# A change to a kernel

A Trainium2 kernel in raw Bass. Each change is traced through the code before it is run; then its result is given, and at the end why.

## The inputs

From the reference program:

~~~python
D_MODEL = 1024
BATCH = 1
SEQ = 512
DEPTH = 1
DEC_BATCH = 8
DEC_SEQ = 4
PAST_LEN = 2048
PAGE_SIZE = 128
DN_HEADS = 8
DN_HEAD_DIM = 128
DN_WIDTH = DN_HEADS * DN_HEAD_DIM
CONV_W = 4
DN_CONV_CH = 3 * DN_WIDTH
DN_CHUNK = 64
NSA_HEADS = 16
NSA_KV_HEADS = 2
NSA_GROUP = NSA_HEADS // NSA_KV_HEADS
NSA_HEAD_DIM = 64
NSA_WIDTH = NSA_HEADS * NSA_HEAD_DIM
NSA_KV_WIDTH = NSA_KV_HEADS * NSA_HEAD_DIM
CMP_BLOCK = 32
CMP_STRIDE = 16
CMP_RATIO = CMP_BLOCK // CMP_STRIDE
SLC_BLOCK = 64
N_SELECT = 16
WINDOW = 512
Q_BLOCK = 64
N_EXPERTS = 64
TOP_K = 6
N_GROUPS = 8
TOPK_GROUPS = 4
D_EXPERT = 256
D_SHARED = 256
ROUTED_SCALE = 2.5
MOE_BLOCK = 128
D_IN_PROJ = 4 * DN_WIDTH + 2 * DN_HEADS + NSA_WIDTH + 6 * NSA_KV_WIDTH + 3 * NSA_HEADS + 2 * D_MODEL
DEEPNORM_ALPHA = (2.0 * DEPTH) ** 0.25
DEEPNORM_BETA = (8.0 * DEPTH) ** -0.25
LN_EPS = 1e-5
RMS_EPS = 1e-6
NEG = -1e30
FORCE_BONUS = 1e6
F32 = jnp.float32
kernel_name = 'hybrid_gdn_nsa_moe_deepnorm_step'
~~~

The reference program's inputs, by name, type and shape:

~~~text
x_prompt: float32 [1, 512, 1024]
x_sample: float32 [8, 4, 1024]
cache_cmp_kv: float32 [1, 160, 128, 2, 2, 64]
cache_slc_kv: float32 [1, 160, 128, 2, 2, 64]
cache_win_kv: float32 [1, 8, 512, 2, 2, 64]
state_delta_S: float32 [1, 8, 8, 128, 128]
state_delta_conv: float32 [1, 8, 3, 3072]
page_table: int32 [8, 16]
w_in: float32 [1, 1024, 8000]
dn_conv_w: float32 [1, 4, 3072]
dn_A_log: float32 [1, 8]
dn_dt_bias: float32 [1, 8]
dn_norm_w: float32 [1, 128]
nsa_cmp_w1: float32 [1, 2, 2048, 64]
nsa_cmp_pos: float32 [1, 2, 32, 64]
nsa_cmp_w2: float32 [1, 2, 64, 64]
w_out: float32 [1, 1024, 1024]
ln1_g: float32 [1, 1024]
ln1_b: float32 [1, 1024]
w_router: float32 [1, 1024, 64]
b_router: float32 [1, 64]
w_exp_gate: float32 [1, 64, 1024, 256]
w_exp_up: float32 [1, 64, 1024, 256]
w_exp_down: float32 [1, 64, 256, 1024]
w_sh_gate: float32 [1, 1024, 256]
w_sh_up: float32 [1, 1024, 256]
w_sh_down: float32 [1, 256, 1024]
ln2_g: float32 [1, 1024]
ln2_b: float32 [1, 1024]
~~~

## The kernel

This version passes the check below. Parts that the changes do not touch are left out, as marked.

~~~python
from contextlib import ExitStack
import numpy as np
import concourse.bass as bass
from concourse import mybir
D = 1024
NP_TOK = 512
NB, NT = 8, 4
NS_TOK = NB * NT
NTOK = NP_TOK + NS_TOK
PAST, PAGE, NPOOL = 2048, 128, 160
NPG = PAST // PAGE
H, DH = 8, 128
CH = 3 * H * DH
QH, KVH, G, HD = 16, 2, 8, 64
# ... lines 15 to 17 left out
NEG = -1e30
P = 128
# ... lines 20 to 23 left out
NCH = NP_TOK // C
LEVELS = 7
RAWW = 3 + NP_TOK + NB * 7
SROW = 3 + NP_TOK
NCMP_P = 31
NCMP_S = 127
# ... lines 30 to 37 left out
KVW = COL_MG - COL_KV
def shape_constants():
# ... lines 40 to 42 left out
    c["ident"] = np.eye(P, dtype=f)
# ... lines 44 to 58 left out
    m = np.arange(NP_TOK)
    dist = i[:, None] - (m[None, :] - 384)
    c["dist"] = np.where(dist >= 0, dist, 1e32).astype(f)
    tq = np.arange(NP_TOK).reshape(4, P)
    c_end = np.arange(NCMP_S) * 16 + 31
    ok = c_end[None, None, :NCMP_P] <= tq[:, :, None]
    bias = -slope[None, None, :, None] * (tq[:, :, None, None] - c_end[None, None, None, :NCMP_P]).astype(f)
    bias = np.where(ok[:, :, None, :], bias, NEG)
    c["cmp_bias"] = bias.transpose(1, 0, 2, 3).reshape(P, 4 * QH * NCMP_P).astype(f)
# ... lines 68 to 95 left out
def build(nc, io):
# ... lines 97 to 100 left out
    ctx = ExitStack()
    with ctx:
        def sb(name, shape, dt=fp32):
            return ctx.enter_context(nc.sbuf_tensor(name, shape, dt))
        def sem(name):
            taken.append(nc.alloc_semaphore(name=f"{name}_{stage[0]}"))
            return taken[-1]
# ... lines 108 to 123 left out
            return ap
        xT = sb("xT", [P, KD, NTOK])
        hT = sb("hT", [P, KD, NTOK])
        kvt = sb("kvt", [P, NTILE, KVW])
        ident = sb("ident", [P, P])
        ones = sb("ones", [P, P])
        tri = sb("tri", [P, P])
        tri_s = sb("tri_s", [NS_TOK, NS_TOK])
        same_s = sb("same_s", [NS_TOK, NS_TOK])
        causal_t = sb("causal_t", [P, P])
        causal_ts = sb("causal_ts", [NS_TOK, NS_TOK])
        rows_s = sb("rows_s", [NS_TOK, NB])
# ... lines 136 to 142 stand in the diff
            def __call__(self, *shape):
                n = width(shape)
                ap = arena[:, self.at:self.at + n]
                self.at += n
                assert self.at <= ARENA, self.at
                return shaped(ap, shape)
        a = Carve()
        xrow = a(NTILE, D)
        wkv = a(KD, KVW + 16)
        b = Carve()
        b.at = ARENA - RING * D
        wh = [b(KD, P) for _ in range(RING)]
# ... lines 155 to 185 left out
        S = [b(P), b(P)]
# ... lines 187 to 193 left out
        qT = q(8, NTOK)
        mgB = q(8, NTOK)
        gt = q(NTILE, QH * 3)
        kcT_s = q(NB, NCMP_S)
        vc_s = q(NB, P)
        kcT_p = q(2, 32)
        vc_p = q(P)
        knT = q(2, NS_TOK)
        QD = q(NB, 64)
        small = q(64)
        low = q.at
        otok = q(NTILE, D)
# ... lines 206 to 212 stand in the diff
        W2kd = q(2, P)
        gk = q(2 * NCMP_S)
# ... lines 215 to 223 stand in the diff
        dupK = q(4, 4, P)
        KT = q(4, NP_TOK)
        dist = q(NP_TOK)
        hbias = q(2, NP_TOK)
        sc_p = [q(2, NP_TOK), q(2, NP_TOK)]
        PT = [q(2, 4, P), q(2, 4, P)]
        cmp_bias = q(4, QH, NCMP_P)
        cmp_any = q(4)
        sc_c = q(QH, 32)
        PcT = q(4, P)
        qd_rows = q(D)
        cst = [q(QH), q(QH)]
# ... lines 236 to 248 left out
        cmp_bias_s = q(NCMP_S)
# ... lines 250 to 256 left out
        orow = q(HD)
# ... lines 258 to 311 left out
        o_scratch = nc.dram_tensor("o_scratch", (3, NB, 2, NT, G * HD), fp32).ap()
# ... lines 313 to 397 left out
        block = block_ctx.enter_context(nc.Block())
        @block.sync
        def _(sp):
            for t, (name, dst) in enumerate((("ident", ident[:, :]), ("tri", tri[:, :]), ("tri_s", tri_s[:, :]),
                                             ("same_s", same_s[:, :]), ("causal_t", causal_t[:, :]),
                                             ("causal_ts", causal_ts[:, :]), ("rows_s", rows_s[:, :]))):
                sp.dma_start(dst, io[name]).then_inc(consts_in, 16)
# ... lines 405 to 412 left out
            for n in range(3):
                cols = slice(n * 256, n * 256 + 256)
                dst = io[("out2", "out3", "out4")[n]][0, 0].rearrange("(t p) s h d -> p t (s h d)", p=P)
                sp.dma_start(dst, kvt[:, 0:4, cols]).then_inc(kv_out, 16)
                rows = kvt[0:NS_TOK, 4, cols]
                if n < 2:
                    dst = io[("out7", "out8")[n]][0].rearrange("b t s h d -> (b t) (s h d)")
                    sp.dma_start(dst, rows).then_inc(kv_out, 16)
                else:
                    for bb in range(NB):
                        sp.dma_start(io["out9"][0, bb, WIN - NT:WIN].rearrange("t s h d -> t (s h d)"),
                                     kvt[bb * NT:bb * NT + NT, 4, cols]).then_inc(kv_out, 16)
# ... lines 425 to 446 left out
            for h in range(H):
# ... lines 448 to 452 left out
                hs = slice(h * P, h * P + P)
# ... lines 454 to 467 left out
        def _(pe):
            mm, tr = nc.tensor.matmul, nc.tensor.transpose
            pe.wait_ge(consts_in, 16 * 7)
            pe.wait_ge(x_in, 32)
            for t in range(NTILE):
                _, n = tok(t)
                for half in range(2):
# ... lines 475 to 477 left out
                    for k in range(4):
                        last = tr(banks[i % 2][:, k * P:k * P + n], xrow[0:n, t, (4 * half + k) * P:(4 * half + k + 1) * P],
                                  ident[0:n, 0:n])
# ... lines 481 to 501 left out
            tr(banks[5][:, 0:96], y[0:96, 0, 0:P], ident[0:96, 0:96]).then_inc(cw_banked, 1)
# ... lines 503 to 518 left out
            def history(h):
# ... lines 520 to 525 left out
                for n in range(3):
                    last = tr(banks[2 * (i % 2)][:, n * 24:(n + 1) * 24], conv_rows[h % 2][0:24, n], ident[0:24, 0:24])
                last.then_inc(pr_banked, 1)
            def delta(h):
                b4, b5, b6, b7 = banks[4], banks[5], banks[6], banks[7]
                S0 = NP_TOK
# ... lines 532 to 537 left out
                for n in range(3):
                    last = tr(b7[0:27, n * P:(n + 1) * P], cg[:, n, :], ident[:, :])
# ... lines 540 to 549 left out
                for c in range(NCH):
                    mm(b4[:, c * P:(c + 1) * P], gb[:, 0, c], ident[:, :], start=True, stop=True)
                for c in range(NCH):
                    mm(b5[:, c * P:(c + 1) * P], gb[:, 1, c], tri[:, :], start=True, stop=True)
                mm(b6[:, 0:32], gb[0:32, 0, 4], ident[0:32, 0:32], start=True, stop=True)
# ... lines 555 to 558 left out
                for c in range(NCH):
                    tr(b7[:, c * P:(c + 1) * P], act[:, 1, c * P:(c + 1) * P], ident[:, :])
# ... lines 561 to 563 left out
                for c in range(NCH):
                    tr(b4[:, c * P:(c + 1) * P], act[:, 2, c * P:(c + 1) * P], ident[:, :])
                tr(b6[0:32, 0:P], act[:, 1, S0:], ident[:, :])
                tr(b6[0:32, P:2 * P], act[:, 2, S0:], ident[:, :]).then_inc(tok_banked, 1)
                for c in range(NCH):
                    cs = slice(c * P, (c + 1) * P)
# ... lines 570 to 573 left out
                for c in range(NCH):
                    cs = slice(c * P, (c + 1) * P)
# ... lines 576 to 581 left out
                for c in range(NCH):
                    tr(b4[:, c * P:(c + 1) * P], U[:, c], ident[:, :])
                tr(b6[0:32, 0:32], U[0:32, 4, 0:32], ident[0:32, 0:32]).then_inc(t_banked, 1)
# ... lines 585 to 613 left out
                for c in range(NCH):
                    n = h * NCH + c
                    cs = slice(c * P, (c + 1) * P)
# ... lines 617 to 652 left out
        def _(sc):
# ... lines 654 to 663 left out
            for t in range(NTILE):
                _, n = tok(t)
                sc.wait_ge(kv_banked, 2 * t + 1)
                actv(kvt[0:n, t, 0:512], banks[2][0:n, :], ACT.Copy).then_inc(kv_ready, 1)
                sc.wait_ge(kv_banked, 2 * t + 2)
                actv(ab[0:n, t, :], banks[3][0:n, 304:320], ACT.Copy)
                actv(kvt[0:n, t, 512:KVW], banks[3][0:n, 0:304], ACT.Copy).then_inc(kv_ready, 1)
# ... lines 671 to 676 left out
            actv(tk["tmpb"][:, :, :], tk["tmpb"][:, :, :], ACT.Ln, bias=1.0).then_inc(ey_ready, 1)
# ... lines 678 to 682 left out
            def save(h, unit):
# ... lines 684 to 691 left out
                b0, b1 = banks[2 * (i % 2)], banks[2 * (i % 2) + 1]
                m = NP_TOK - HALF
                sc.wait_ge(pr_banked, i + 1)
                if unit < 3:
                    r = raw[h % 2]
                    actv(r[:, unit, 3:3 + HALF], b0[:, 0:HALF], ACT.Copy)
                    actv(r[:, unit, 3 + HALF:SROW], b1[:, 0:m], ACT.Copy)
                    actv(r[:, unit, SROW:].rearrange("p (b s) -> p b s", s=7)[:, :, 3:7],
                         b1[:, m:HALF].rearrange("p (b s) -> p b s", s=4), ACT.Copy).then_inc(pr_saved, 1)
                elif unit == 3:
                    for n in range(3):
                        last = actv(raw[h % 2][:, n, SROW:].rearrange("p (b s) -> p b s", s=7)[:, :, 0:3],
                                    b0[:, n * 24:(n + 1) * 24].rearrange("p (b s) -> p b s", s=3), ACT.Copy)
                    last.then_inc(pr_saved, 1)
                else:
                    actv(zm[h % 2][:, unit - 4, 0:HALF], b0[:, 0:HALF], ACT.Copy)
                    actv(zm[h % 2][:, unit - 4, HALF:], b1[:, 0:HALF], ACT.Copy).then_inc(pr_saved, 1)
# ... lines 709 to 716 left out
            def delta(h):
                b4, b5, b6, b7 = banks[4], banks[5], banks[6], banks[7]
                S0 = NP_TOK
# ... lines 720 to 727 left out
                actv(rn[:, 0, 0:S0], b4[:, :], ACT.Ln, bias=eps[:, 0:1])
                actv(rn[:, 1, 0:S0], b5[:, :], ACT.Ln, bias=eps[:, 0:1])
                step(actv(rn[:, :, S0:], b6[:, 0:64].rearrange("p (a b) -> p a b", a=2), ACT.Ln, bias=eps[:, 0:1]))
# ... lines 731 to 772 left out
                actv(rn[:, 1, 0:S0], b7[:, :], ACT.Ln, scale=1.0 / DH, bias=eps[:, 0:1])
                step(actv(rn[:, 1, S0:], b6[:, 0:32], ACT.Ln, scale=1.0 / DH, bias=eps[:, 0:1]))
# ... lines 775 to 783 left out
        def _(pool):
# ... lines 785 to 794 left out
            for h in range(H):
                if h >= 1:
                    pool.wait_ge(bc_banked, h)
                for n, src in enumerate((tk["beta"], tk["gg"])):
                    last = nc.gpsimd.tensor_copy(gb[:, n], src[:, :, h:h + 1].to_broadcast([P, NTILE, P]))
# ... lines 800 to 803 left out
                nc.gpsimd.tensor_copy(cg[:, :, 0:3], raw[h % 2][:, :, NP_TOK:NP_TOK + 3])
# ... lines 805 to 818 left out
        def _(dve):
# ... lines 820 to 860 left out
            def conv_act(h, i):
# ... lines 862 to 864 left out
                V.scalar_tensor_tensor(act[:, i, 0:NP_TOK], ey[:, i, 0:NP_TOK], 1.0, y[:, i, 0:NP_TOK], ALU.add, ALU.mult)
                ev, yv = (v[:, i, SROW:SROW + 49].rearrange("p (b s) -> p b s", s=7)[:, :, 0:4] for v in (ey, y))
                step(V.scalar_tensor_tensor(act[:, i, NP_TOK:NP_TOK + 28].rearrange("p (b s) -> p b s", s=4), ev, 1.0, yv,
                                            ALU.add, ALU.mult))
                if i == 2:
                    end = slice(SROW + 49, SROW + 53)
                    step(V.scalar_tensor_tensor(act[:, :, NP_TOK + 28:], ey[:, :, end], 1.0, y[:, :, end], ALU.add, ALU.mult), act_ready)
            def delta(h):
                b4, b5, b6, b7 = banks[4], banks[5], banks[6], banks[7]
                S0 = NP_TOK
# ... lines 875 to 891 left out
                for dst, src, ssrc, s in ((kbg, b7[:, :], b6[0:32, 0:P], bg), (kdec, b7[:, :], b6[0:32, 0:P], kd),
                                          (vb, b4[:, :], b6[0:32, P:2 * P], hbeta)):
                    step(V.tensor_tensor(dst[:, 0:4], chunks(src), s[:, 0:4, h:h + 1].to_broadcast([P, 4, P]), ALU.mult))
                    last = V.tensor_scalar(dst[0:32, 4], ssrc, s[0:32, 4, h:h + 1], None, ALU.mult)
# ... lines 896 to 906 left out
                step(V.tensor_tensor(U[:, 0:4], U[:, 0:4], ident[:, :].rearrange("p (o i) -> p o i", o=1).to_broadcast([P, 4, P]), ALU.add))
                step(V.tensor_tensor(U[0:32, 4, 0:32], U[0:32, 4, 0:32], ident[0:32, 0:32], ALU.add), u_ready)
# ... lines 909 to 947 left out
        block_ctx.close()
        end_block()
        dve_step = sem("dve_step")
        act_step = sem("act_step")
        wh_in = [sem(f"wh_in{i}") for i in range(RING)]
        ids_in = sem("ids_in")
        w1_in = sem("w1_in")
        c2_in = sem("c2_in")
        att_in = sem("att_in")
        dec_in = sem("dec_in")
        pool_step = sem("pool_step")
        prj_banked = sem("prj_banked")
# ... lines 960 to 967 stand in the diff
        bias_saved = sem("bias_saved")
        tp_banked = sem("tp_banked")
        tp_saved_a = sem("tp_saved_a")
        tp_saved_v = sem("tp_saved_v")
        gather_turns = sem("gather_turns")
        hid_banked = sem("hid_banked")
        gelu_done = sem("gelu_done")
        cmpo_banked = sem("cmpo_banked")
        cmpo_saved = sem("cmpo_saved")
        gt_tanh = sem("gt_tanh")
        gt_ready = sem("gt_ready")
# ... lines 979 to 1025 left out
        page_in = [sem(f"page_in{i}") for i in range(GRING)]
        block_ctx = ExitStack()
        block = block_ctx.enter_context(nc.Block())
        @block.sync
        def _(sp):
            w = io["w_in"][0].rearrange("(k p) n -> p k n", p=P)
            pages = io["page_table"].rearrange("(o b) p -> o (b p)", o=1)
            sp.dma_start(page_all[:, :], pages.to_broadcast([P, NB * NPG])).then_inc(ids_in, 16)
            sp.dma_start(page_ids[0:1, :], pages).then_inc(ids_in, 16)
            sp.dma_start(pair_row, io["pair_row"]).then_inc(ids_in, 16)
            for n in range(16):
                if n >= RING:
# ... lines 1038 to 1051 stand in the diff
                half = slice(kv * 64, kv * 64 + 64)
                sp.dma_start(W2k[half, half], w2[0]).then_inc(c2_in, 16)
                sp.dma_start(W2v[half, half], w2[1]).then_inc(c2_in, 16)
                for dup in range(2):
                    sp.dma_start(W2kd[half, kv, dup * 64:dup * 64 + 64], w2[0]).then_inc(c2_in, 16)
            sp.wait_ge(prj_banked, 16)
            sp.wait_ge(ids_in, 48)
            slc_pool = io["cache_slc_kv"][0].rearrange("n p s h d -> n p (s h d)")
            def selected_pages(pair, b2):
                with sp.Fori(0, NPG) as i:
                    page = sp.value_load(page_ids[0:1, bass.ds(i + NPG * (2 * pair + b2), 1)], min_val=0, max_val=NPOOL - 1)
                    sp.dma_start(slc_raw[pair % 2][b2][:, bass.ds(i, 1), :], slc_pool[bass.ds(page, 1)].rearrange("o p c -> p o c")).then_inc(slc_in[pair % 2], 16)
# ... lines 1064 to 1070 left out
            for dst, name in ((slc_bias_s, "slc_bias_s"), (win_bias_s, "win_bias_s"), (cmp_bias_s, "cmp_bias_s"),
                              (cover[0:NCMP_S], "cover"), (forced, "forced"), (group, "group"), (kv_rows, "kv_rows")):
                sp.dma_start(dst, io[name]).then_inc(dec_in, 16)
# ... lines 1074 to 1099 left out
        def _(pe):
            mm, tr = nc.tensor.matmul, nc.tensor.transpose
            for n in range(16):
                blk = n
                pe.wait_ge(wh_in[blk % RING], 16 * (blk // RING + 1))
                if n >= 2:
                    pe.wait_ge(prj_saved, n - 1)
                for half in range(2):
                    for k in range(KD):
                        last = mm(banks[2 * (n % 2) + half][:, 0:HALF], wh[blk % RING][:, k, :],
                                  xT[:, k, half * HALF:(half + 1) * HALF], start=(k == 0), stop=(k == KD - 1))
                last.then_inc(prj_banked, 1)
# ... lines 1112 to 1137 stand in the diff
                i, s = divmod(f, 2)
                pe.wait_ge(gelu_done, f + 2)
                pe.wait_ge(cmpo_saved, f + 1)
                if s == 0:
                    mm(banks[6][:, 0:2 * NCMP_S], W2k, gk, start=True, stop=True).then_inc(cmpo_banked, 1)
                else:
# ... lines 1144 to 1168 stand in the diff
            pe.wait_ge(gelu_done, 1)
            for kv in range(2):
                mm(banks[6][:, kv * 32:kv * 32 + NCMP_P], W2kd[:, kv], gk[:, 0:NCMP_P], start=True, stop=True)
            mm(banks[7][:, 0:P], gv[:, 0:P], W2v, start=True, stop=True).then_inc(cmpo_banked, 1)
            for f in range(8):
                pe.wait_ge(tp_saved_a, 4 * f + 4)
                pe.wait_ge(tp_saved_v, 4 * f + 4)
# ... lines 1176 to 1185 stand in the diff
            second(7)
            pe.wait_ge(dup_ready, 1)
            for n in range(4):
                if n >= 2:
                    pe.wait_ge(kt_saved, n - 1)
                for t in range(4):
                    last = tr(banks[n % 2][:, t * P:t * P + P], dupK[:, n, t], ident[:, :])
                last.then_inc(kt_banked, 1)
            pe.wait_ge(kt_saved, 4)
            for t in range(4):
                if t >= 1:
                    pe.wait_ge(co_saved, t)
                for hd in range(QH):
                    half = slice(hd % 2 * 64, hd % 2 * 64 + 64)
                    last = mm(banks[4 * (hd % 2)][:, hd // 2 * 32:hd // 2 * 32 + NCMP_P], qT[half, hd // 2, t * P:t * P + P],
                              kcT_p[half, hd // 8, 0:NCMP_P], start=True, stop=True)
                last.then_inc(cs_banked, 1)
                pe.wait_ge(cs_ready, t + 1)
                for j in range(4):
                    last = tr(banks[1][:, j * P:j * P + P], sc_c[:, 4 * j:4 * j + 4, :].rearrange("p a b -> p (a b)"), ident[:, :])
                last.then_inc(pct_banked, 1)
                pe.wait_ge(pct_saved, t + 1)
                for hd in range(QH):
                    rows = slice(hd % 4 * 32, hd % 4 * 32 + 32)
                    kv = hd // 8
                    last = mm(banks[(2, 3, 5, 6)[hd % 4]][:, hd // 4 * 64:hd // 4 * 64 + 64], PcT[rows, hd // 4], vc_p[rows, kv * 64:kv * 64 + 64],
# ... lines 1212 to 1214 left out
            def scores(i):
# ... lines 1216 to 1218 left out
                half = slice(hd % 2 * 64, hd % 2 * 64 + 64)
# ... lines 1220 to 1223 left out
            def values(i):
# ... lines 1225 to 1229 left out
                for br in range(2):
                    c0 = (br + 1) * 256 + P + hd // 8 * 64
                    for k in range(t + 1):
                        last = mm(banks[6 + i % 2][:, br * 64:br * 64 + 64], PT[i % 2][:, br, k], kvt[:, k, c0:c0 + 64],
# ... lines 1234 to 1236 left out
            for i in range(64):
# ... lines 1238 to 1242 left out
                for br in range(2):
                    for k in range(i % 4 + 1):
                        last = tr(banks[4 + br][:, k * P:k * P + P], sc_p[i % 2][:, br, k * P:k * P + P], ident[:, :])
# ... lines 1246 to 1248 left out
            for m in range(8):
                last = tr(banks[m // 4][0:NS_TOK, m % 4 * P:m % 4 * P + P], qT[:, m, NP_TOK:], ident[:, :])
            last.then_inc(qr_banked, 1)
            pe.wait_ge(qr_saved, 1)
            for g in range(G):
                last = tr(banks[2][:, g * NS_TOK:(g + 1) * NS_TOK], dupK[0:NS_TOK, g // 4, g % 4], ident[0:NS_TOK, 0:NS_TOK])
            for br in range(2):
                last = tr(banks[3][:, br * NS_TOK:(br + 1) * NS_TOK], kvt[0:NS_TOK, 4, (br + 1) * 256:(br + 1) * 256 + P],
                          ident[0:NS_TOK, 0:NS_TOK])
# ... lines 1258 to 1263 left out
            for job, (pair, br) in enumerate(SAMPLE_JOBS):
                if br < 0:
                    if job >= 1:
                        pe.wait_ge(od_saved, job)
                    for b2 in range(2):
                        half = slice(64 * b2, 64 * b2 + 64)
                        last = mm(banks[0][half, 0:NCMP_S], QD[:, 2 * pair + b2], kcT_s[:, 2 * pair + b2], start=True, stop=True)
                    last.then_inc(sd_banked, 1)
                    pe.wait_ge(sd_exp, job + 1)
                    tr(banks[1][0:NCMP_S, 0:P], Ss[:, 0:NCMP_S], ident[:, :]).then_inc(ptd_banked, 1)
                    ptd += 1
                    pe.wait_ge(ptd_saved, ptd)
                    for b2 in range(2):
                        half = slice(64 * b2, 64 * b2 + 64)
                        last = mm(banks[6][half, 0:P], PTs[0:NCMP_S, 0, half], vc_s[0:NCMP_S, 2 * pair + b2], start=True, stop=True)
                    last.then_inc(od_banked, 1)
                    mm(banks[2][:, 0:NBLK], PTs[0:NCMP_S, 0], cover[0:NCMP_S], start=True, stop=True).then_inc(imp_banked, 1)
# ... lines 1281 to 1290 left out
                for g in range(2 * ntile // 4):
# ... lines 1292 to 1294 left out
                    for j in range(4):
                        last = tr(banks[4 + ktg % 2][:, j * P:j * P + P], rows[b2][:, t0 + j, 0:P], ident[:, :])
# ... lines 1297 to 1301 left out
                for c in range(ntile // 4 + 1):
                    for b2 in range(2):
                        half = slice(64 * b2, 64 * b2 + 64)
# ... lines 1305 to 1311 left out
                for g in range(ntile // 4):
                    if g >= 2:
                        pe.wait_ge(ptd_saved, ptd - 1)
                    for j in range(4):
                        last = tr(banks[4 + g % 2][:, j * P:j * P + P], Ss[:, (4 * g + j) * P:(4 * g + j + 1) * P], ident[:, :])
                    if g == ntile // 4 - 1:
                        last = tr(banks[7][0:NS_TOK, 0:P], Ss[:, nk:nk + NS_TOK], ident[:, :])
# ... lines 1319 to 1321 left out
                for b2 in range(2):
                    half = slice(64 * b2, 64 * b2 + 64)
                    for j in range(ntile):
                        mm(banks[6][half, 0:P], PTs[:, j, half], rows[b2][:, j, P:256], start=(j == 0), stop=False)
                    last = mm(banks[6][half, 0:P], PTs[0:NS_TOK, 16, half], kvt[0:NS_TOK, 4, (br + 1) * 256 + P:(br + 2) * 256],
# ... lines 1327 to 1329 left out
            for t in range(NTILE):
                _, n = tok(t)
                for half in range(2):
# ... lines 1333 to 1335 left out
                    for k in range(4):
                        last = tr(banks[i % 2][:, k * P:k * P + n], otok[0:n, t, (4 * half + k) * P:(4 * half + k + 1) * P],
                                  ident[0:n, 0:n])
                    last.then_inc(of_banked, 1)
        @block.scalar
        def _(sc):
            actv = nc.scalar.activation
            step = Steps(sc, act_step)
            for n in range(16):
                sc.wait_ge(prj_banked, n + 1)
                dst = qT[:, n] if n < 8 else mgB[:, n - 8]
                for half in range(2):
                    last = actv(dst[:, half * HALF:(half + 1) * HALF], banks[2 * (n % 2) + half][:, 0:HALF], ACT.Copy)
                last.then_inc(prj_saved, 1)
            sc.wait_ge(prj_saved, 16)
            actv(mgB, mgB, ACT.Tanh, scale=0.5)
            actv(gt[:, 0:4], kvt[:, 0:4, 768:816], ACT.Tanh, scale=0.5)
            actv(gt[0:NS_TOK, 4], kvt[0:NS_TOK, 4, 768:816], ACT.Tanh, scale=0.5).then_inc(gt_tanh, 1)
            def turned(n):
                f, j = divmod(n, 4)
# ... lines 1356 to 1369 stand in the diff
                    sc.wait_ge(cmpo_banked, f + 2)
                    actv(kcT_s[:, 2 * i:2 * i + 2], banks[6][:, 0:2 * NCMP_S].rearrange("p (b n) -> p b n", b=2), ACT.Copy).then_inc(cmpo_saved, 1)
                else:
# ... lines 1373 to 1394 stand in the diff
            sc.wait_ge(cmpo_banked, 1)
            actv(kcT_p[:, :, 0:NCMP_P], banks[6][:, 0:64].rearrange("p (k n) -> p k n", k=2)[:, :, 0:NCMP_P], ACT.Copy).then_inc(cmpo_saved, 1)
            actv(vc_p, banks[7][:, 0:P], ACT.Copy).then_inc(cmpo_saved, 1)
            for f in range(8):
                for j in range(4):
                    if f < 7:
                        turned(4 * f + 4 + j)
# ... lines 1402 to 1412 stand in the diff
                actv(KT[:, n], banks[n % 2][:, :], ACT.Copy).then_inc(kt_saved, 1)
            for t in range(4):
                sc.wait_ge(cs_max, t + 1)
                actv(sc_c[:, :, 0:NCMP_P], sc_c[:, :, 0:NCMP_P], ACT.Exp).then_inc(cs_exp, 1)
                sc.wait_ge(pct_banked, t + 1)
                actv(PcT, banks[1][:, :].rearrange("p (j n) -> p j n", j=4), ACT.Copy).then_inc(pct_saved, 1)
                sc.wait_ge(co_banked, t + 1)
                for j in range(4):
                    last = actv(otok[:, t].rearrange("p (a j d) -> p j a d", j=4, d=HD)[:, j],
                                banks[(2, 3, 5, 6)[j]][:, 0:256].rearrange("p (a d) -> p a d", d=HD), ACT.Copy)
                last.then_inc(co_saved, 1)
            def exps(i):
                n = (i % 4 + 1) * P
                sc.wait_ge(at_max, 2 * (i + 1))
                for br in range(2):
                    last = actv(sc_p[i % 2][:, br, 0:n], sc_p[i % 2][:, br, 0:n], ACT.Exp, scale=-1.0, bias=ast[i % 4][:, br:br + 1],
# ... lines 1429 to 1440 left out
            for half in range(2):
                src = banks[half][0:NS_TOK, :].rearrange("p (g d) -> p g d", g=G)
                last = actv(dupK[0:NS_TOK, 0:2].rearrange("p a b c -> p (a b) c")[:, :, half * 64:half * 64 + 64], src, ACT.Copy)
# ... lines 1444 to 1449 left out
            for job, (pair, br) in enumerate(SAMPLE_JOBS):
                nk = (NCMP_S, PAST + NS_TOK, WIN + NS_TOK)[br + 1]
# ... lines 1452 to 1459 left out
                actv(Ss[:, 0:nk], Ss[:, 0:nk], ACT.Exp, bias=sst[:, 1:2], accum_out=sst[:, 2:3]).then_inc(sd_sum, 1)
                if br < 0:
                    ptd += 1
                    sc.wait_ge(ptd_banked, ptd)
                    actv(PTs[0:NCMP_S, 0], banks[1][0:NCMP_S, 0:P], ACT.Copy).then_inc(ptd_saved, 1)
# ... lines 1465 to 1475 left out
        def _(pool):
            step = Steps(pool, pool_step)
            for kv in range(2):
                step(nc.gpsimd.memset(W2kd[kv * 64:kv * 64 + 64, 1 - kv], 0.0))
                for wt in (W2k, W2v):
                    step(nc.gpsimd.memset(wt[kv * 64:kv * 64 + 64, 64 - kv * 64:128 - kv * 64], 0.0))
            step(nc.gpsimd.memset(QD, 0.0), q_zeroed)
            step(nc.gpsimd.memset(gv[:, 0:P], 0.0), q_zeroed)
# ... lines 1484 to 1493 left out
            for br in range(2):
                for kv in range(2):
                    c0 = (br + 1) * 256 + kv * 64
                    for half in range(2):
                        step(nc.gpsimd.tensor_copy(dupK[:, 2 * br + kv, :, half * 64:half * 64 + 64], kvt[:, 0:4, c0:c0 + 64]))
# ... lines 1499 to 1503 left out
                step(nc.gpsimd.tensor_scalar(hbias[:, hd % 2], dist, -8.0 * SLOPES[hd], None, ALU.mult), hb_ready)
        @block.vector
        def _(dve):
            step = Steps(dve, dve_step)
            V = nc.vector
            dve.wait_ge(ids_in, 48)
            for half in range(2):
                rows = slice(64 * half, 64 * half + 64)
                every = page_all[rows, :].rearrange("p (g e) -> p g e", e=2)[:, :, half]
                last = V.tensor_scalar(pair_ids[rows, :], every, 64.0, pair_row[rows, 0:1], ALU.mult, ALU.add)
                if half == 0:
# ... lines 1515 to 1552 stand in the diff
            for t in range(4):
                live = sc_c[:, :, 0:NCMP_P]
                wide = lambda v: v.rearrange("p (h o) -> p h o", o=1).to_broadcast([P, QH, NCMP_P])
                dve.wait_ge(cs_banked, t + 1)
                if t >= 1:
                    dve.wait_ge(pct_banked, t)
                for odd in range(2):
                    step(V.scalar_tensor_tensor(live.rearrange("p (h o) c -> p o h c", o=2)[:, odd],
                                                banks[4 * odd][:, 0:256].rearrange("p (h c) -> p h c", c=32)[:, :, 0:NCMP_P], 0.125,
                                                cmp_bias[:, t].rearrange("p (h o) c -> p o h c", o=2)[:, odd], ALU.mult, ALU.add))
                step(V.tensor_reduce(cst[0], live, AX.X, ALU.max))
                step(V.tensor_tensor(live, live, wide(cst[0]), ALU.subtract), cs_max)
# ... lines 1565 to 1571 left out
            def maxima(i):
# ... lines 1573 to 1578 left out
                for br in range(2):
                    V.tensor_tensor_reduce(out=sc_p[i % 2][:, br, 0:n], in0=banks[2 * (i % 2) + br][:, 0:n],
                                           in1=hbias[:, hd % 2, NP_TOK - n:], scale=-0.125, scalar=3e38, op0=ALU.add, op1=ALU.min,
                                           accum_out=ast[i % 4][:, br:br + 1]).then_inc(at_max, 1)
            def combine(i):
                hd, t = divmod(i, 4)
                a = ast[i % 4]
                dst = otok[:, t, hd * 64:hd * 64 + 64]
# ... lines 1587 to 1589 left out
                step(V.scalar_tensor_tensor(dst, banks[6 + i % 2][:, 0:64], a[:, 6:7], dst, ALU.mult, ALU.add))
                step(V.scalar_tensor_tensor(dst, banks[6 + i % 2][:, 64:128], a[:, 7:8], dst, ALU.mult, ALU.add), at_done)
# ... lines 1592 to 1605 left out
            for kv in range(2):
                half = slice(kv * 64, kv * 64 + 64)
                last = V.tensor_copy(QD[half, :, kv * 32:kv * 32 + 32].rearrange("p b (t g) -> p b t g", g=G),
# ... lines 1609 to 1611 left out
            for job, (pair, br) in enumerate(SAMPLE_JOBS):
                nk = (NCMP_S, PAST + NS_TOK, WIN + NS_TOK)[br + 1]
                dve.wait_ge(sd_banked, job + 1)
                if br < 0:
                    step(V.scalar_tensor_tensor(Ss[:, 0:NCMP_S], banks[0][:, 0:NCMP_S], 0.125, cmp_bias_s, ALU.mult, ALU.add))
                else:
                    bias = (slc_bias_s, win_bias_s)[br]
                    for c in range((4, 1)[br]):
                        cs = slice(c * 512, c * 512 + 512)
                        step(V.scalar_tensor_tensor(Ss[:, cs], banks[c][:, :], 0.125, bias[:, cs], ALU.mult, ALU.add))
# ... lines 1622 to 1649 left out
            od = [odec[0:n, br * D:(br + 1) * D].rearrange("p (h d) -> p h d", d=HD) for br in range(3)]
            og = [g4[0:n, 4, :, br:br + 1].to_broadcast([n, QH, HD]) for br in range(3)]
            o4 = otok[0:n, 4].rearrange("p (h d) -> p h d", d=HD)
# ... lines 1653 to 1657 left out
            for t in range(NTILE):
                t0, n = tok(t)
                for half in range(2):
                    i = 2 * t + half
                    ks = slice(4 * half, 4 * half + 4)
# ... lines 1663 to 1695 left out
        block = block_ctx.enter_context(nc.Block())
# ... lines 1697 to 1716 left out
        def _(pe):
            mm, tr = nc.tensor.matmul, nc.tensor.transpose
# ... lines 1719 to 1727 left out
            for t in range(NTILE):
                t0, n = tok(t)
                pe.wait_ge(x1_ready, t + 1)
                for half in range(2):
# ... lines 1732 to 1734 left out
                    for k in range(4):
                        last = tr(banks[4 + i % 2][:, k * P:k * P + n], x1[0:n, t, (4 * half + k) * P:(4 * half + k + 1) * P], ident[0:n, 0:n])
# ... lines 1737 to 1745 left out
            for t in range(NTILE):
# ... lines 1747 to 1753 left out
                for f in range(2):
                    last = tr(banks[1][:, f * P:f * P + n], shs[1][0:n, f * P:f * P + P], ident[0:n, 0:n])
# ... lines 1756 to 1773 left out
        def _(sc):
            actv = nc.scalar.activation
            step = Steps(sc, act_step)
            for t in range(NTILE):
                n = tok(t)[1]
                sc.wait_ge(var_ready, t + 1)
                step(actv(lnst[0:n, 2:3], lnst[0:n, 1:2], ACT.Ln, bias=eps[0:n, 1:2]))
# ... lines 1781 to 1798 left out
        def _(dve):
# ... lines 1800 to 1811 left out
            for t in range(NTILE):
                n = tok(t)[1]
                dve.wait_ge(o_banked, t + 1)
                for half in range(2):
                    cs = slice(half * 512, half * 512 + 512)
# ... lines 1817 to 1820 left out
            score, sel_, tmp, tmp2, pre, pre2 = rt
# ... lines 1822 to 1826 left out
            for t in range(NTILE):
# ... lines 1828 to 1832 left out
                for half in range(2):
                    cs = slice(half * 512, half * 512 + 512)
# ... lines 1835 to 1857 left out
            step(V.tensor_tensor(tmp, sel_, sixth, ALU.is_gt))
            step(V.tensor_reduce(cnt, tmp, AX.X, ALU.add))
# ... lines 1860 to 1869 left out
            step(V.tensor_tensor(tmp, tmp, tmp2, ALU.add))
            G_ = R[:, :, 2]
            step(V.tensor_tensor(G_, score, tmp, ALU.mult))
# ... lines 1873 to 1876 left out
            for p0 in (32, 64):
                step(V.memset(tmp[p0:2 * p0, 4], 0.0))
            step(V.tensor_copy(mask, tmp), mask_ready)
# ... lines 1880 to 1916 left out
        block = block_ctx.enter_context(nc.Block())
# ... lines 1918 to 1974 left out
        def _(pe):
            mm, tr = nc.tensor.matmul, nc.tensor.transpose
# ... lines 1977 to 1983 left out
            def turn(e, u):
                pe.wait_ge(xg_in[u % 2], (e // 2 + 1) * 16 if isinstance(e, int) else (e - u % 2) * 8 + 16)
                for k in range(KD):
                    last = tr(banks[k // 4][:, k % 4 * P:(k % 4 + 1) * P], xg[u % 2][:, k * P:(k + 1) * P], ident[:, :])
                last.then_inc(xt_banked, 1)
            def expert(e, half, u, last):
# ... lines 1990 to 2000 left out
                for f in range(2):
                    ins = tr(banks[3][:, f * P:(f + 1) * P], hid[:, f * P:(f + 1) * P], ident[:, :])
# ... lines 2003 to 2096 left out
        block = block_ctx.enter_context(nc.Block())
        PASSES = (NTOK + P - 1) // P - 1
        def for_each_expert(eng, expert, before=None):
# ... lines 2100 to 2133 left out
        def _(pe):
            mm, tr = nc.tensor.matmul, nc.tensor.transpose
            def expert(e, n):
# ... lines 2137 to 2142 left out
                for k in range(KD):
                    last = tr(banks[k // 4][:, k % 4 * P:(k % 4 + 1) * P], xg[0][:, k * P:(k + 1) * P], ident[:, :])
# ... lines 2145 to 2151 left out
                for f in range(2):
                    last = tr(banks[3][:, f * P:(f + 1) * P], hid[:, f * P:(f + 1) * P], ident[:, :])
# ... lines 2154 to 2206 left out
        block = block_ctx.enter_context(nc.Block())
        y_view = y_rows.rearrange("(t k) d -> t k d", k=TOP_K)
        @block.sync
        def _(sp):
            def store(t):
                sp.wait_ge(out_ready, t + 1)
                dst = io["out0"][0, t * P:(t + 1) * P] if t < 4 else io["out1"].rearrange("b t d -> (b t) d")
                sp.dma_start(dst, x1[0:tok(t)[1], t]).then_inc(out_done, 16)
# ... lines 2215 to 2223 left out
        def _(sc):
            actv = nc.scalar.activation
            step = Steps(sc, act_step)
            for t in range(NTILE):
                n = tok(t)[1]
                sc.wait_ge(var_ready, t + 1)
                step(actv(lnst[0:n, 2:3], lnst[0:n, 1:2], ACT.Ln, bias=eps[0:n, 1:2]))
# ... lines 2231 to 2253 left out
INS = ["x_prompt", "x_sample", "cache_cmp_kv", "cache_slc_kv", "cache_win_kv", "state_delta_S", "state_delta_conv",
       "page_table", "w_in", "dn_conv_w", "dn_A_log", "dn_dt_bias", "dn_norm_w", "nsa_cmp_w1", "nsa_cmp_pos", "nsa_cmp_w2",
       "w_out", "ln1_g", "ln1_b", "w_router", "b_router", "w_exp_gate", "w_exp_up", "w_exp_down",
       "w_sh_gate", "w_sh_up", "w_sh_down", "ln2_g", "ln2_b"]
KV = (2, KVH, HD)
OUTS = [(1, NP_TOK, D), (NB, NT, D),
        (1, 1, NP_TOK) + KV, (1, 1, NP_TOK) + KV, (1, 1, WIN) + KV, (1, 1, H, DH, DH), (1, 1, 3, CH),
        (1, NB, NT) + KV, (1, NB, NT) + KV, (1, NB, WIN) + KV, (1, NB, H, DH, DH), (1, NB, 3, CH)]
def kernel(**inputs):
# ... lines 2263 to 2265 left out
    arrays, io = {}, {}
    named = {n: np.ascontiguousarray(inputs[n]) for n in INS}
    named.update(shape_constants())
    for name, v in named.items():
        arrays[f"in_{name}"] = v
        io[name] = nc.dram_tensor(f"in_{name}", v.shape, mybir.dt.from_np(v.dtype), kind="ExternalInput").ap()
    for i, shape in enumerate(OUTS):
        io[f"out{i}"] = nc.dram_tensor(f"out_{i}", shape, mybir.dt.float32, kind="ExternalOutput").ap()
# ... lines 2274 to 2276 left out
~~~

## The check

Each version is built for the chip and then run in the instruction-level simulator with its race detector on. The run must end, and the outputs must be finite and agree with the reference within bounds. A version can fail by a data race, a semaphore race, a deadlock, NaN or inf, wrong values, a read of memory that it has not written, or a refusal by the build. The simulator fills memory that was never written with NaN and refuses most reads of bytes that still belong to an earlier tile. The race detector takes semaphore waits and drains, with what follows from them, as order. Queue order serves between TensorE's matmuls and transposes, except in the row-tile case below; on another engine it does not order a compute instruction's write after an earlier compute instruction's read, whatever the distance. It also counts as data races, when nothing orders them, two engines on one PSUM bank and 32-partition quadrant, reads included; two matmuls from different row tiles of one tiling mode into one bank and quadrant; and two Pool instructions in which different Q7 cores both read or both write the same 16 partitions, the cores being counted from each operand's start partition. A wait on an engine's compute instruction covers its earlier compute instructions. Most reads of SBUF or PSUM bytes last written under another tensor's name are refused, padding included.

## Change 1, to the kernel above

~~~diff
--- before.py
+++ after.py
@@ -136,7 +136,8 @@
         ab = sb("ab", [P, NTILE, 16])
         eps = sb("eps", [P, 2])
         arena = sb("arena", [P, ARENA])
-        banks = [ctx.enter_context(nc.psum_tensor(f"bank{i}", [P, 512], fp32)) for i in range(8)]
+        psum = ctx.enter_context(nc.psum_tensor("bank", [P, 8 * 512], fp32))
+        banks = [psum[:, i * 512:(i + 1) * 512] for i in range(8)]
         class Carve:
             def __init__(self):
                 self.at = 0
@@ -206,7 +207,7 @@
         keep = q.at
         q.at = low
         ring = q(GRING, 512)
-        W1 = q(2, 16, P)
+        W1 = q(2, 16, HD)
         pos_rows = q(2, P)
         W2k = q(P)
         W2v = q(P)
@@ -215,9 +216,7 @@
         gv = q(2 * NCMP_S)
         cbias = q(2)
         pair_row = q(1)
-        hsum = q(2 * NCMP_S)
-        tmp = q(2 * NCMP_S)
-        kvT_p = q(2, NP_TOK + 32)
+        kvT_p = q(2, 2, 272)
         kvT = [q(2, PAST), xT.rearrange("p k n -> p (k n)")[:, 0:2 * PAST].rearrange("p (b n) -> p b n", b=2)]
         assert q.at <= ARENA, q.at
         q.at = keep
@@ -960,8 +959,6 @@
         prj_saved = sem("prj_saved")
         q_zeroed = sem("q_zeroed")
         pair_ids_ready = sem("pair_ids_ready")
-        half_moved = sem("half_moved")
-        half_added = sem("half_added")
         own_banked = sem("own_banked")
         own_saved = sem("own_saved")
         own_saved_v = sem("own_saved_v")
@@ -1038,14 +1035,8 @@
                     sp.wait_ge(prj_banked, n - RING + 1)
                 c0 = COL_NQ + n * P if n < 8 else COL_MG + D + (n - 8) * P
                 sp.dma_start(wh[n % RING], w[:, :, c0:c0 + P]).then_inc(wh_in[n % RING], 16)
-            w1 = io["nsa_cmp_w1"][0].rearrange("s (r q d) e -> d s q r e", r=2, q=16)
-            posv = io["nsa_cmp_pos"][0].rearrange("s r d -> r s d")
-            for kv in range(2):
-                half = slice(kv * 64, kv * 64 + 64)
-                for s in range(2):
-                    for r in range(2):
-                        sp.dma_start(W1[half, s, :, r * HD:r * HD + HD], w1[:, s, :, r]).then_inc(w1_in, 16)
-                sp.dma_start(pos_rows[0:32, :, half], posv).then_inc(c2_in, 16)
+            sp.dma_start(W1, io["nsa_cmp_w1"][0].rearrange("s (c q) e -> q s c e", q=P)).then_inc(w1_in, 16)
+            sp.dma_start(pos_rows[0:16], io["nsa_cmp_pos"][0].rearrange("s (c b) d -> c s (b d)", b=2)).then_inc(c2_in, 16)
             w2 = io["nsa_cmp_w2"][0]
             sp.wait_ge(q_zeroed, 1)
             for kv in range(2):
@@ -1112,26 +1103,26 @@
             pe.wait_ge(prj_saved, 16)
             def turn_block(n):
                 f, j = divmod(n, 4)
-                if n >= 1:
-                    pe.wait_ge(tp_saved_a, n)
-                    pe.wait_ge(tp_saved_v, n)
+                if n >= 2:
+                    pe.wait_ge(tp_saved_a, n - 1)
+                    pe.wait_ge(tp_saved_v, n - 1)
                 for g in range(4):
                     group = 16 * (f // 2) + 4 * j + g
                     if f % 2 == 0:
                         pe.wait_ge(page_in[group % GRING], 16 * (group // GRING + 1))
                     for b in range(2):
                         c0 = b * 256 + f % 2 * P
-                        last = tr(banks[g // 2][:, g % 2 * 256 + b * P:g % 2 * 256 + b * P + P],
+                        last = tr(banks[2 * (n % 2) + g // 2][:, g % 2 * 256 + b * P:g % 2 * 256 + b * P + P],
                                   ring[:, group % GRING, c0:c0 + P], ident[:, :])
                 last.then_inc(tp_banked, 1)
             def hidden(f, j):
                 s = f % 2
-                for p in range(4 * j, 4 * j + 4):
-                    subs = kvT[s][:, p % 2].rearrange("p (n q) -> p n q", q=8)
+                for c in range(4 * j, 4 * j + 4):
                     for h in range(2):
                         half = slice(h * 64, h * 64 + 64)
-                        last = mm(banks[2 + 2 * s + h][:, 0:256], W1[half, s, p, :], subs[half, :, p // 2],
-                                  start=(p == 0), stop=(p == 15))
+                        subs = kvT[s][:, h].rearrange("p (b n q) -> p b n q", b=2, q=8)
+                        last = mm(banks[4 + s][half, 0:2 * NCMP_S], W1[:, s, c, :], subs[:, :, c // 8:c // 8 + NCMP_S, c % 8],
+                                  start=(c == 0), stop=(c == 15))
                 if j == 3:
                     last.then_inc(hid_banked, 1)
             def second(f):
@@ -1144,25 +1135,25 @@
                     for b2 in range(2):
                         last = mm(banks[7][0:NCMP_S, b2 * P:(b2 + 1) * P], gv[:, b2 * NCMP_S:(b2 + 1) * NCMP_S], W2v, start=True, stop=True)
                     last.then_inc(cmpo_banked, 1)
-            pe.wait_ge(c2_in, 16 * 10)
+            pe.wait_ge(c2_in, 16 * 9)
             for s in range(2):
                 for t in range(4):
-                    last = tr(banks[2 + s][:, t * P:t * P + P], kvt[:, t, s * P:s * P + P], ident[:, :])
+                    last = tr(banks[4 + s][:, t * P:t * P + P], kvt[:, t, s * P:s * P + P], ident[:, :])
             for s in range(2):
-                last = tr(banks[6][:, s * 32:s * 32 + 32], pos_rows[0:32, s, :], ident[0:32, 0:32])
+                last = tr(banks[6][:, s * 16:s * 16 + 16], pos_rows[0:16, s, :], ident[0:16, 0:16])
             last.then_inc(own_banked, 1)
             turn_block(0)
+            turn_block(1)
             pe.wait_ge(own_saved, 1)
             pe.wait_ge(own_saved_v, 1)
-            pe.wait_ge(w1_in, 16 * 8)
+            pe.wait_ge(w1_in, 16)
             for s in range(2):
-                subs = kvT_p[:, s].rearrange("p (n q) -> p n q", q=16)
-                for p in range(16):
+                for c in range(16):
                     for h in range(2):
                         half = slice(h * 64, h * 64 + 64)
-                        last = mm(banks[2 + 2 * s + h][:, 0:34], W1[half, s, p, :], subs[half, :, p], start=(p == 0), stop=(p == 15))
-                if s == 0:
-                    turn_block(1)
+                        subs = kvT_p[:, s, h].rearrange("p (n q) -> p n q", q=8)
+                        last = mm(banks[4 + s][half, 0:33], W1[:, s, c, :], subs[:, c // 8:c // 8 + 33, c % 8],
+                                  start=(c == 0), stop=(c == 15))
             last.then_inc(hid_banked, 1)
             turn_block(2)
             turn_block(3)
@@ -1176,10 +1167,8 @@
                 for j in range(4):
                     if f < 7:
                         turn_block(4 * f + 4 + j)
-                    if j == 0 and f < 2:
-                        pe.wait_ge(half_added, 2)
-                    elif j == 0:
-                        pe.wait_ge(half_added, f + 1)
+                    if j == 0:
+                        pe.wait_ge(gelu_done, max(f, 1))
                     hidden(f, j)
                     if j == 1 and f >= 1:
                         second(f - 1)
@@ -1356,14 +1345,11 @@
                 sc.wait_ge(tp_banked, n + 1)
                 if f >= 2:
                     sc.wait_ge(hid_banked, f)
-                actv(kvT[f % 2][:, :, j * 512:j * 512 + 256].rearrange("p b (g n) -> p g b n", n=P),
-                     banks[0][:, :].rearrange("p (g b n) -> p g b n", g=2, b=2), ACT.Copy).then_inc(tp_saved_a, 1)
-            def move(s, m):
-                b0, b1 = ([banks[2 + 2 * s + h][:, 0:m * (NCMP_S + 1)].rearrange("p (b n) -> p b n", b=m) for h in range(2)]
-                          if m == 2 else [banks[2 + 2 * s + h][:, 0:34].rearrange("p (b n) -> p b n", b=1) for h in range(2)])
-                w = NCMP_S if m == 2 else 33
-                actv(tmp[0:64, 0:m * w].rearrange("p (b n) -> p b n", b=m), b0[64:128, :, 1:1 + w], ACT.Copy)
-                actv(tmp[64:128, 0:m * w].rearrange("p (b n) -> p b n", b=m), b1[0:64, :, 0:w], ACT.Copy).then_inc(half_moved, 1)
+                src = psum[:, n % 2 * 1024:n % 2 * 1024 + 1024].rearrange("p (g b n) -> p g b n", b=2, n=P)
+                for h in range(2):
+                    half = slice(h * 64, h * 64 + 64)
+                    last = actv(kvT[f % 2][half, h, j * 512:j * 512 + 512].rearrange("p (g n) -> p g n", n=P), src[half, :, h], ACT.Copy)
+                last.then_inc(tp_saved_a, 1)
             def second(f):
                 i, s = divmod(f, 2)
                 if s == 0:
@@ -1373,22 +1359,23 @@
                     sc.wait_ge(cmpo_banked, f + 2)
                     actv(vc_s[0:NCMP_S, 2 * i:2 * i + 2], banks[7][0:NCMP_S, 0:2 * P].rearrange("p (b n) -> p b n", b=2), ACT.Copy).then_inc(cmpo_saved, 1)
             sc.wait_ge(own_banked, 1)
-            actv(kvT_p[:, 0, 0:NP_TOK], banks[2][:, :], ACT.Copy)
-            actv(kvT_p[:, :, NP_TOK:], banks[6][:, 0:64].rearrange("p (s n) -> p s n", s=2), ACT.Copy).then_inc(own_saved, 1)
+            for s in range(2):
+                src = banks[4 + s].rearrange("p (n b) -> p n b", b=2)
+                for h in range(2):
+                    half = slice(h * 64, h * 64 + 64)
+                    actv(kvT_p[half, s, h, 0:256], src[half, :, h], ACT.Copy)
+            for h in range(2):
+                last = actv(kvT_p[:, :, h, 256:272], banks[6][:, 0:32].rearrange("p (s n) -> p s n", s=2), ACT.Copy)
+            last.then_inc(own_saved, 1)
             turned(0)
             turned(1)
             sc.wait_ge(q_zeroed, 2)
             sc.wait_ge(hid_banked, 1)
             for s in range(2):
-                if s == 1:
-                    sc.wait_ge(half_added, 1)
-                move(s, 1)
-                sc.wait_ge(half_added, s + 1)
-                step(actv(cbias[:, s:s + 1], hsum[:, 32:33], ACT.Copy), bias_saved)
-                if s == 0:
-                    step(actv(gk[:, 0:NCMP_P], hsum[:, 0:NCMP_P], ACT.Gelu_apprx_tanh, bias=cbias[:, 0:1]), bias_saved)
+                step(actv(cbias[:, s:s + 1], banks[4 + s][:, 32:33], ACT.Copy), bias_saved)
+            actv(gk[:, 0:NCMP_P], banks[4][:, 0:NCMP_P], ACT.Gelu_apprx_tanh, bias=cbias[:, 0:1])
             for j in range(4):
-                last = actv(gv[:, 32 * j:32 * j + NCMP_P], hsum[:, 0:NCMP_P], ACT.Gelu_apprx_tanh, bias=cbias[:, 1:2])
+                last = actv(gv[:, 32 * j:32 * j + NCMP_P], banks[5][:, 0:NCMP_P], ACT.Gelu_apprx_tanh, bias=cbias[:, 1:2])
             last.then_inc(gelu_done, 1)
             turned(2)
             turned(3)
@@ -1402,11 +1389,9 @@
                     if j == 1 and f >= 1:
                         second(f - 1)
                 sc.wait_ge(hid_banked, f + 2)
-                move(f % 2, 2)
-                sc.wait_ge(half_added, f + 3)
                 if f >= 2:
                     sc.wait_ge(cmpo_banked, f)
-                actv((gk, gv)[f % 2], hsum, ACT.Gelu_apprx_tanh, bias=cbias[:, f % 2:f % 2 + 1]).then_inc(gelu_done, 1)
+                actv((gk, gv)[f % 2], banks[4 + f % 2][:, 0:2 * NCMP_S], ACT.Gelu_apprx_tanh, bias=cbias[:, f % 2:f % 2 + 1]).then_inc(gelu_done, 1)
             second(7)
             for n in range(4):
                 sc.wait_ge(kt_banked, n + 1)
@@ -1515,38 +1500,30 @@
                     step(last)
             step(last, pair_ids_ready)
             dve.wait_ge(own_banked, 1)
-            V.tensor_copy(kvT_p[:, 1, 0:NP_TOK], banks[3][:, :]).then_inc(own_saved_v, 1)
+            for s in range(2):
+                src = banks[4 + s].rearrange("p (n b) -> p n b", b=2)
+                for h in range(2):
+                    half, other = slice(h * 64, h * 64 + 64), slice(64 - h * 64, 128 - h * 64)
+                    last = V.tensor_copy(kvT_p[other, s, h, 0:256], src[half, :, 1 - h])
+            last.then_inc(own_saved_v, 1)
             def turned(n):
                 f, j = divmod(n, 4)
                 dve.wait_ge(tp_banked, n + 1)
                 if f >= 2:
                     dve.wait_ge(hid_banked, f)
-                V.tensor_copy(kvT[f % 2][:, :, j * 512 + 256:j * 512 + 512].rearrange("p b (g n) -> p g b n", n=P),
-                              banks[1][:, :].rearrange("p (g b n) -> p g b n", g=2, b=2)).then_inc(tp_saved_v, 1)
-            def add_halves(s, m, count):
-                w, every = (NCMP_S, NCMP_S + 1) if m == 2 else (33, 34)
-                b0, b1 = [banks[2 + 2 * s + h][:, 0:m * every].rearrange("p (b n) -> p b n", b=m) for h in range(2)]
-                dst, src = [v[:, 0:m * w].rearrange("p (b n) -> p b n", b=m) for v in (hsum, tmp)]
-                dve.wait_ge(half_moved, count)
-                V.tensor_tensor(dst[0:64], b0[0:64, :, 0:w], src[0:64], ALU.add)
-                step(V.tensor_tensor(dst[64:128], b1[64:128, :, 1:1 + w], src[64:128], ALU.add), half_added)
-            for n in range(2):
-                turned(n)
-            add_halves(0, 1, 1)
-            dve.wait_ge(bias_saved, 2)
-            add_halves(1, 1, 2)
-            for n in range(2, 4):
+                src = psum[:, n % 2 * 1024:n % 2 * 1024 + 1024].rearrange("p (g b n) -> p g b n", b=2, n=P)
+                for h in range(2):
+                    half, other = slice(h * 64, h * 64 + 64), slice(64 - h * 64, 128 - h * 64)
+                    last = V.tensor_copy(kvT[f % 2][other, h, j * 512:j * 512 + 512].rearrange("p (g n) -> p g n", n=P), src[half, :, 1 - h])
+                last.then_inc(tp_saved_v, 1)
+            for n in range(4):
                 turned(n)
             dve.wait_ge(gt_tanh, 1)
             step(V.tensor_scalar(mgB, mgB, 1.0, 0.5, ALU.add, ALU.mult))
             step(V.tensor_scalar(gt[:, 0:4], gt[:, 0:4], 1.0, 0.5, ALU.add, ALU.mult))
             step(V.tensor_scalar(gt[0:NS_TOK, 4], gt[0:NS_TOK, 4], 1.0, 0.5, ALU.add, ALU.mult), gt_ready)
-            for f in range(8):
-                if f < 7:
-                    for j in range(4):
-                        turned(4 * f + 4 + j)
-                dve.wait_ge(gelu_done, f + 1)
-                add_halves(f % 2, 2, f + 3)
+            for n in range(4, 32):
+                turned(n)
             dve.wait_ge(dup_ready, 1)
             dve.wait_ge(att_in, 16 * 3)
             g4 = gt.rearrange("p t (h b) -> p t h b", b=3)
~~~

### Trace

Step 1. The hunks in order.
- PSUM becomes one tensor `psum` of 8*512 fp32; `banks[i]` become 512-wide slices of it.
- `W1` shrinks to (2,16,64). `hsum` and `tmp` go. `kvT_p` becomes (2,2,272).
- Semaphores `half_moved` and `half_added` go.
- W1 and pos loads become one DMA each.
- `turn_block` alternates banks 0,1 and 2,3. `hidden` contracts over 128 partitions into banks 4 and 5.
- The own-token section uses banks 4, 5 and 6, and a c2_in count of 9.
- `half_added` waits on PE become `gelu_done`.
- ACT: `turned` splits by partition half and parity; `move` goes; own copies and Gelu read PSUM directly.
- DVE: own copies and `turned` take the other parity; `add_halves` goes.

Step 2. Is there space, and are the slices legal? `W1` drops from 4096 to 2048 words per partition, `hsum` and `tmp` go, and `kvT_p` stays at 2*2*272 = 1088 = 2*(512+32). The region shrinks. The PSUM tensor is 16 KiB per partition, exactly the eight banks, and each slice starts on a 2 KiB boundary. Space is no concern.

Step 3. Do the loads and their counts agree? `"s (c q) e -> q s c e"` with q=128 puts W1 row token*64+d at c = token//2, partition (token%2)*64+d. One DMA gives w1_in 16, and PE waits for 16. For c2_in: one pos DMA, and per kv W2k, W2v and two dups, so 1+2*4 = 9, matching `pe.wait_ge(c2_in, 16 * 9)`. `pos_rows[0:16]` holds 16 pairs of 128 values, and `tr(... pos_rows[0:16, s, :], ident[0:16, 0:16])` reads only those rows. Counts agree.

Step 4. Is the pair layout consistent? In a turn, column b*256+f%2*128 of ring has token parity b and two heads of 64 rows. After the transpose, PSUM partition half h is head h, and the column has (g, b, n). ACT takes `src[half, :, h]` into `kvT[..][half, h]`: head h, parity h, partitions of parity h. DVE takes `src[half, :, 1 - h]` into `other`: head h, parity 1-h, partitions of parity 1-h. Together they fill all 128 partitions for both heads. `hidden` reads n+c//8, c%8 for c 0..15: pairs 8n..8n+15, which is 32 tokens at stride 16. The largest index is 1+126 = 127 < 128. Values hold.

For the own tokens, 272/8 = 34 groups; c//8+33 reaches 34. Column 32 covers pairs 256..271, which is the position term, so `banks[4 + s][:, 32:33]` is the bias. All of it is written by the two engines plus the ACT copy of bank 6.

Step 5. PE ordering. turn_block(n) writes the banks of n-2 and waits for tp_saved_a and tp_saved_v at n-1, meaning turned(0..n-2) are done. n=2 waits 1; n=31 waits 30. hidden(f) reuses bank 4+f%2, last read by the Gelu of f-2, which makes gelu_done f; the code waits `max(f, 1)`. f=0 and f=1 wait 1, the own Gelu; f=7 waits 7. kvT reuse: turned for f>=2 waits hid_banked f, and hidden(f-2) makes it f. These close, with no cycle visible: the removed half_moved and half_added have both their increments and waits gone.

The two column tiles h=0 and h=1 write partitions 0-63 and 64-127 of one bank. The PSUM page of the Trainium skill says zero regions go by bank and quadrant, so each `start=(c == 0)` clears only its own half. Contraction is over 128 partitions, so no separate row tiles arise.

Step 6. Which engines read which banks in the own section? PE transposes into banks 4 and 5, and then `last.then_inc(own_banked, 1)`. ACT does `sc.wait_ge(own_banked, 1)`, then for s=0, h=0 reads `src[half, :, h]` of `banks[4]`, partitions 0:64, even columns. DVE does `dve.wait_ge(own_banked, 1)`, then for s=0, h=0 reads `src[half, :, 1 - h]` of `banks[4]`, partitions 0:64, odd columns.

Is there an order between them? ACT increments only own_saved at the end of its copies, and DVE only own_saved_v; both are waited on by PE alone in the printed code. No printed wait makes either engine follow the other. So ACT and DVE read bank 4, quadrants 0 and 1, with nothing between them; next come quadrants 2 and 3, then bank 5. In the earlier version ACT read `banks[2]` and DVE `banks[3]`, which kept them apart; the new code removes that separation.

Do different columns excuse it? The PSUM page says a ScalarE read against a VectorE read on one bank and 32-partition quadrant raises the collision, even at disjoint columns. The check states the same, reads included. This does not close.

Step 7. Does the same happen in `turned`? For n=0 both engines wait `tp_banked` 1 and take src = psum[:, 0:1024], banks 0 and 1. ACT h=0 reads partitions 0:64 at parity 0; DVE h=0 reads partitions 0:64 at parity 1. Same banks, same quadrants. n=1 uses banks 2 and 3 in the same way, n=17 likewise, and n=31 likewise. The tp_saved_a and tp_saved_v increments go to PE and not to each other. Before, ACT had `banks[0]` and DVE `banks[1]`. It repeats in all 32 turns.

Step 8. The writes of those copies: ACT writes partitions `half`, DVE `other`, for the same h. For h=0 ACT writes 0:64 and DVE 64:128, so SBUF bytes are disjoint. Only PSUM conflicts.

Step 9. The remaining ACT chain: `cbias` is written through `step` and then read as a bias; the body of `Steps` is left out. gk of 254 columns is read by second(f) after gelu_done f+2, and overwritten after cmpo_banked f for f>=2, as before. Gelu reads banks 4 and 5 on ACT alone, after hid_banked, so there is no partner there.

Could the build object first? An operand spanning two banks is an ACT and DVE read, and the advanced-details page says trn2 can read several PSUM banks in one instruction. Partition starts are 0 and 64, with 64 lanes. Nothing printed suggests a refusal.

Step 10. Weighing. Layout, counts, space and PE waits hold. The unordered pairing of ACT and DVE reads on banks 4 and 5, and then on banks 0 to 3, is present on every schedule, since no wait orders the two engines. The forecast is a data race of the PSUM bank kind, first met at the own-token copies.

Verdict before the run: it fails with a data race (chance of passing: 4 in 100).

### Result

The version failed with a data race.

~~~text
PsumBankConflict: PSUM bank conflict (core 0): Activation READ(bank) and the earlier DVE READ(bank) both use PSUM bank 4, partitions 0-31, and nothing orders them: the earlier instruction is DVE instruction #555 and engine Activation is only synchronized with DVE instructions through #552.
Prior Instruction I-9739 : DVE TensorCopy wait:S[own_banked_1]>=1 out=[dt.float32@arena_set+2421031:[[37400, 64], [1, 256]]] in=[dt.float32@bank_set+2049:[[4096, 64], [2, 256]]] 
Current Instruction I-8572 : ACT Activation wait:S[own_banked_1]>=1 out=[dt.float32@arena_set+27431:[[37400, 64], [1, 256]]] in=[dt.float32@bank_set+2048:[[4096, 64], [2, 256]], 0, 1, 0] func=ActivationFunctionType.Copy 
~~~

## Trying a fix

Step 6 found it: DVE #555 and the Activation copy both wait only own_banked_1, then read bank 4, partitions 0-31. Step 7 gives the same slip in `turned`. The repair must separate source quadrants: ACT takes partitions 0:64, DVE 64:128, each copying both parities.

~~~diff
--- before.py
+++ after.py
@@ -1349,5 +1349,5 @@
                 for h in range(2):
                     half = slice(h * 64, h * 64 + 64)
-                    last = actv(kvT[f % 2][half, h, j * 512:j * 512 + 512].rearrange("p (g n) -> p g n", n=P), src[half, :, h], ACT.Copy)
+                    last = actv(kvT[f % 2][half, 0, j * 512:j * 512 + 512].rearrange("p (g n) -> p g n", n=P), src[0:64, :, h], ACT.Copy)
                 last.then_inc(tp_saved_a, 1)
             def second(f):
@@ -1364,5 +1364,5 @@
                 for h in range(2):
                     half = slice(h * 64, h * 64 + 64)
-                    actv(kvT_p[half, s, h, 0:256], src[half, :, h], ACT.Copy)
+                    actv(kvT_p[half, s, 0, 0:256], src[0:64, :, h], ACT.Copy)
             for h in range(2):
                 last = actv(kvT_p[:, :, h, 256:272], banks[6][:, 0:32].rearrange("p (s n) -> p s n", s=2), ACT.Copy)
@@ -1505,5 +1505,5 @@
                 for h in range(2):
                     half, other = slice(h * 64, h * 64 + 64), slice(64 - h * 64, 128 - h * 64)
-                    last = V.tensor_copy(kvT_p[other, s, h, 0:256], src[half, :, 1 - h])
+                    last = V.tensor_copy(kvT_p[other, s, 1, 0:256], src[64:128, :, 1 - h])
             last.then_inc(own_saved_v, 1)
             def turned(n):
@@ -1515,5 +1515,5 @@
                 for h in range(2):
                     half, other = slice(h * 64, h * 64 + 64), slice(64 - h * 64, 128 - h * 64)
-                    last = V.tensor_copy(kvT[f % 2][other, h, j * 512:j * 512 + 512].rearrange("p (g n) -> p g n", n=P), src[half, :, 1 - h])
+                    last = V.tensor_copy(kvT[f % 2][other, 1, j * 512:j * 512 + 512].rearrange("p (g n) -> p g n", n=P), src[64:128, :, 1 - h])
                 last.then_inc(tp_saved_v, 1)
             for n in range(4):
~~~

ACT now reads only quadrants 0 and 1 for head 0, DVE only 2 and 3 for head 1. Destinations still cover both heads and parities once, and every count is unchanged. The remaining risk is a fault hidden behind the first: the arena shift beneath `sc_c`, whose Pool waits are left out, or an operand spanning two banks. Neither has printed evidence against it, so a pass is likely. Chance of passing: 84 in 100.

The patched version passed the check.

The run confirms that splitting the source partitions cures the fault; it was not run on a chip. The split in `turned` was not tested alone. Both engines can still copy at once, and nothing of the change is given up but the split by parity. The forecast's "must separate source quadrants" is too strong: a wait between the two engines' reads, or a different bank for each engine, would also satisfy the rule. No other place needs mending.

## Why change 1 failed

The deciding rule stands in the check and on the PSUM page of the Trainium skill: two engines on one bank and 32-partition quadrant must be ordered, reads included, even at disjoint columns. Before the change these copies kept the engines on different banks, and where `move` and `add_halves` shared banks, the `half_moved` wait ordered them.

By the same page a chip is harmed when the two overlap: status 1004 and wrong data in the readers.

The trace in hindsight. Step 6 decided it, and it holds: it looked for an order between the two readers, found none, and refused the excuse of disjoint columns.

Step 7's second place, the 32 turns on banks 0 to 3, is not in the message; the failing run shows nothing of it. It follows from the same rule, and the patched version no longer has it, since its `turned` splits by partitions as well.

The doubt in step 9 about a build refusal is settled: the program was built and ran. Step 9 left the body of `Steps` unseen, but the finding does not rest on it.

To carry over. When a change lets ScalarE and VectorE share the evacuation of a PSUM bank, compare the banks and partition quadrants of each pair of their accesses that no wait orders; splitting by column parity within a bank does not separate them, splitting at partition 64 does.
